# A change to a kernel

A Trainium2 kernel in Tile. Each change is traced through the code before it is run; then its result is given, and at the end why.

## The inputs

From the reference program:

~~~python
D_MODEL = 2048
BATCH = 1
SEQ = 256
DEPTH = 2
MIX_WIDTH = D_MODEL
HEAD_DIM = 128
Q_BLOCK = 128
SB_WIDTH = MIX_WIDTH // 2
SB_HEADS = SB_WIDTH // HEAD_DIM
SC_WIDTH = MIX_WIDTH - SB_WIDTH
SC_GROUPS = SC_WIDTH // HEAD_DIM
CONV_WIDTH = 3
CHUNK = 128
SG_WIDTH = MIX_WIDTH // 2
SG_GROUP_DIM = 128
SG_GROUPS = SG_WIDTH // SG_GROUP_DIM
FOX_WIDTH = MIX_WIDTH - SG_WIDTH
FOX_HEADS = FOX_WIDTH // HEAD_DIM
IN_AB = 3 * SB_WIDTH + 3 * SC_WIDTH
IN_CD = 2 * SG_WIDTH + 3 * FOX_WIDTH + FOX_HEADS
D_FF = 5632
EPS = 1e-6
kernel_name = "hybrid_stickbreak_shortconv_chunkgmlp_fox_block"
_drawn_inputs = setup_inputs
def setup_inputs(seed: int = 0) -> dict:
    key = jax.random.key(seed)
    ks = iter(jax.random.split(key, 32))
    f32 = jnp.float32
    def w(shape, fan_in):
        return jax.random.normal(next(ks), shape, f32) * (fan_in ** -0.5)
    def gain(n):
        return 1.0 + 0.02 * jax.random.normal(next(ks), (n,), f32)
    inp = {}
    inp["x"] = jax.random.normal(next(ks), (BATCH, SEQ, D_MODEL), f32)
    inp["l0_mix_norm_g"] = gain(D_MODEL)
    inp["l0_w_in"] = w((D_MODEL, IN_AB), D_MODEL)
    inp["l0_sc_conv_w"] = w((CONV_WIDTH, SC_WIDTH), CONV_WIDTH)
    inp["l0_w_out"] = w((MIX_WIDTH, D_MODEL), MIX_WIDTH)
    inp["l0_ffn_norm_g"] = gain(D_MODEL)
    inp["l0_ffn_up"] = w((D_MODEL, 2 * D_FF), D_MODEL)
    inp["l0_ffn_conv_w"] = w((CONV_WIDTH, 2 * D_FF), CONV_WIDTH)
    inp["l0_ffn_down"] = w((D_FF, D_MODEL), D_FF)
    inp["l1_mix_norm_g"] = gain(D_MODEL)
    inp["l1_w_in"] = w((D_MODEL, IN_CD), D_MODEL)
    inp["l1_fox_b_f"] = 1.0 + 0.5 * jax.random.normal(next(ks), (FOX_HEADS,), f32)
    inp["l1_sg_w"] = w((SG_GROUPS, CHUNK, CHUNK), CHUNK)
    inp["l1_sg_b"] = 1.0 + 0.1 * jax.random.normal(next(ks), (SG_GROUPS, CHUNK), f32)
    inp["l1_sg_norm_g"] = gain(SG_WIDTH)
    inp["l1_w_out"] = w((MIX_WIDTH, D_MODEL), MIX_WIDTH)
    inp["l1_ffn_norm_g"] = gain(D_MODEL)
    inp["l1_ffn_up"] = w((D_MODEL, 2 * D_FF), D_MODEL)
    inp["l1_ffn_conv_w"] = w((CONV_WIDTH, 2 * D_FF), CONV_WIDTH)
    inp["l1_ffn_down"] = w((D_FF, D_MODEL), D_FF)
    inp["final_norm_g"] = gain(D_MODEL)
    return inp
def setup_inputs(seed=0):
    import zlib
    import numpy as np
    out = dict(_drawn_inputs(seed))
    spreads = {}
    factors = {'l0_ffn_norm_g': 4.036,
     'l1_mix_norm_g': 4.796,
     'l1_sg_norm_g': 72.167,
     'l1_ffn_norm_g': 23.494,
     'final_norm_g': 23.655,
     'l1_sg_b': 2.948,
     'l1_fox_b_f': 2.993}
    for name, (base, spread) in spreads.items():
        noise = np.random.default_rng([zlib.crc32(name.encode()), seed]).standard_normal(out[name].shape)
        drawn = base * np.exp(spread * noise) if base else spread * noise
        out[name] = __import__('jax').numpy.asarray(drawn.astype(out[name].dtype))
    for name, factor in factors.items():
        out[name] = (out[name] * factor).astype(out[name].dtype)
    return out
~~~

## The kernel

This version passes the check below.

~~~python
import math
from collections import deque
from contextlib import ExitStack
import concourse.bass as bass
import concourse.tile as tile
from concourse import mybir
from concourse._compat import with_exitstack
F32 = mybir.dt.float32
F32R = mybir.dt.float32r
BF16 = mybir.dt.bfloat16
AF = mybir.ActivationFunctionType
ALU = mybir.AluOpType
AX = mybir.AxisListType
P = 128
T = 256
D = 2048
KD = D // P
DFF = 5632
HD = 128
NEG = -3.0e38
EPS = 1e-6
QSCALE = HD ** -0.5
GELU_C = math.sqrt(2.0 / math.pi)
RAW_BUFS = 5
HI_BUFS = 4
LO_BUFS = 4
ACT_BUFS = 18
T1_BUFS = 20
T2_BUFS = 4
MM_BUFS = 5
AT_BUFS = 3
HP = 400
START = [("x", 0), ("w", 0), ("x", 1), ("w", 1), ("x", 2), ("w", 2), ("x", 3), ("w", 3)]
@with_exitstack
def trunk(
    ctx: ExitStack,
    tc: tile.TileContext,
    x,
    l0_mix_norm_g,
    l0_w_in,
    l0_sc_conv_w,
    l0_w_out,
    l0_ffn_norm_g,
    l0_ffn_up,
    l0_ffn_conv_w,
    l0_ffn_down,
    l1_mix_norm_g,
    l1_w_in,
    l1_fox_b_f,
    l1_sg_w,
    l1_sg_b,
    l1_sg_norm_g,
    l1_w_out,
    l1_ffn_norm_g,
    l1_ffn_up,
    l1_ffn_conv_w,
    l1_ffn_down,
    final_norm_g,
    out,
):
    nc = tc.nc
    cp = ctx.enter_context(tc.tile_pool(name="cp", bufs=1))
    rawp = ctx.enter_context(tc.tile_pool(name="rawp", bufs=RAW_BUFS))
    hip = ctx.enter_context(tc.tile_pool(name="hip", bufs=HI_BUFS))
    lop = ctx.enter_context(tc.tile_pool(name="lop", bufs=LO_BUFS))
    actp = ctx.enter_context(tc.tile_pool(name="actp", bufs=ACT_BUFS))
    t1p = ctx.enter_context(tc.tile_pool(name="t1p", bufs=T1_BUFS))
    t2p = ctx.enter_context(tc.tile_pool(name="t2p", bufs=T2_BUFS))
    smp = ctx.enter_context(tc.tile_pool(name="smp", bufs=8))
    mmp = ctx.enter_context(tc.tile_pool(name="mmp", bufs=MM_BUFS, space=bass.MemoryType.PSUM))
    atp = ctx.enter_context(tc.tile_pool(name="atp", bufs=AT_BUFS, space=bass.MemoryType.PSUM))
    uid = [0]
    def nm(s):
        uid[0] += 1
        return f"{s}_{uid[0]}"
    def t1(s="t"):
        return t1p.tile([P, T], F32, tag="t1", name=nm(s))
    def t2(s="u"):
        return t2p.tile([P, 768], F32, tag="t2", name=nm(s))
    def at(s="at"):
        return atp.tile([P, 512], F32, tag="at", name=nm(s))
    def small(w=1):
        return smp.tile([P, 8], F32, tag="sm", name=nm("sm"))[:, :w]
    ident = cp.tile([P, P], F32, name="ident")
    nc.gpsimd.memset(ident, 1.0)
    nc.gpsimd.affine_select(out=ident, in_=ident, pattern=[[-1, P]], compare_op=ALU.is_equal,
                            fill=0.0, base=0, channel_multiplier=1)
    ones = cp.tile([P, P], F32, name="ones")
    nc.gpsimd.memset(ones, 1.0)
    nc.scalar.activation(small(2), ones[:, :2], AF.Sqrt)
    nones = cp.tile([P, P], F32, name="nones")
    nc.gpsimd.memset(nones, -1.0)
    ntri = cp.tile([P, P], F32, name="ntri")
    nc.gpsimd.affine_select(out=ntri, in_=nones, pattern=[[-1, P]], compare_op=ALU.is_ge,
                            fill=0.0, base=0, channel_multiplier=1)
    ntri_r = cp.tile([P, P], F32R, name="ntri_r")
    nc.vector.tensor_copy(ntri_r, ntri)
    nones_r = cp.tile([P, P], F32R, name="nones_r")
    nc.vector.tensor_copy(nones_r, nones)
    idb = cp.tile([P, P], BF16, name="idb")
    nc.vector.tensor_copy(idb, ident)
    m01 = cp.tile([P, P], F32, name="m01")
    nc.gpsimd.affine_select(out=m01, in_=ones, pattern=[[1, P]], compare_op=ALU.is_gt,
                            fill=0.0, base=0, channel_multiplier=-1)
    zb = cp.tile([P, P], BF16, name="zb")
    nc.gpsimd.memset(zb, 0.0)
    sb_neg = cp.tile([P, P], BF16, name="sb_neg")
    nc.gpsimd.affine_select(out=sb_neg, in_=zb, pattern=[[1, P]], compare_op=ALU.is_gt,
                            fill=NEG, base=0, channel_multiplier=-1)
    fx_neg = cp.tile([P, P], BF16, name="fx_neg")
    nc.gpsimd.affine_select(out=fx_neg, in_=zb, pattern=[[-1, P]], compare_op=ALU.is_ge,
                            fill=NEG, base=0, channel_multiplier=1)
    g0row = cp.tile([KD, P], F32, name="g0row")
    nc.scalar.dma_start(g0row, l0_mix_norm_g.rearrange("(r p) -> r p", p=P))
    NV = 4 * KD + 8 + 24
    vrow = cp.tile([NV, P], F32, name="vrow")
    g0 = cp.tile([P, KD], F32, name="g0")
    vec = cp.tile([P, NV], F32, name="vec")
    def gcol(i, kt):
        if i == 0:
            return g0[:, kt:kt + 1]
        return vec[:, (i - 1) * KD + kt:(i - 1) * KD + kt + 1]
    def sgn(g):
        return vec[:, 4 * KD + g:4 * KD + g + 1]
    def scw(k, g):
        c = 4 * KD + 8 + k * 8 + g
        return vec[:, c:c + 1]
    waiting, active, limit = deque(), [], [1]
    def tick():
        while waiting and len(active) < limit[0]:
            active.append(waiting.popleft())
        for t in list(active):
            if next(t, 0) == 0:
                active.remove(t)
    def drain():
        while waiting or active:
            tick()
    def rsqrt_of(dst, ss, scale, mk):
        v = mk()
        nc.vector.tensor_scalar(out=v, in0=ss, scalar1=scale[0], scalar2=scale[1], op0=ALU.mult, op1=ALU.add)
        s = mk()
        nc.scalar.activation(s, v, AF.Sqrt)
        r = mk()
        nc.vector.reciprocal(r, s)
        nc.vector.tensor_mul(s, r, r)
        nc.vector.tensor_mul(s, s, v)
        nc.vector.tensor_scalar(out=s, in0=s, scalar1=-0.5, scalar2=1.5, op0=ALU.mult, op1=ALU.add)
        nc.vector.tensor_mul(dst, r, s)
    res = [[cp.tile([P, 512], F32, tag=f"res{b}{g}", name=f"res{b}{g}") for g in range(4)] for b in range(2)]
    sst = cp.tile([P, 2, 4], F32, name="sst")
    rstd = cp.tile([P, T], F32, name="rstd")
    rtok = cp.tile([P, 2], F32, name="rtok")
    xg = [None] * KD
    def squares(g):
        for b in range(2):
            junk = actp.tile([P, 512], F32, tag="act", name=nm("junk"))
            nc.scalar.activation(junk, res[b][g], AF.Square, accum_out=sst[:, b, g:g + 1])
    def make_xg(src, kt, i):
        xg[kt] = cp.tile([P, 2, T], F32R, tag=f"xg{kt}", name=nm("xg"))
        nc.scalar.activation(xg[kt][:, 0, :], src, AF.Copy, scale=gcol(i, kt))
        nc.vector.scalar_tensor_tensor(out=xg[kt][:, 1, :], in0=src, scalar=gcol(i, kt),
                                       in1=xg[kt][:, 0, :].bitcast(F32), op0=ALU.mult, op1=ALU.subtract)
    def to_features(g, i):
        for n in range(4):
            px = at("px")
            for b in range(2):
                nc.tensor.transpose(px[:, b * P:(b + 1) * P], res[b][g][:, n * P:(n + 1) * P], ident)
            make_xg(px[:, :T], g * 4 + n, i)
    def norm_task(delay):
        for _ in range(delay):
            yield 1
        ss = small(2)
        nc.vector.tensor_reduce(out=ss, in_=sst, axis=AX.X, op=ALU.add)
        rsqrt_of(rtok, ss, (1.0 / D, EPS), lambda: small(2))
        yield 1
        ps = at("ss")
        for b in range(2):
            d = t1("dg")[:, :P]
            nc.vector.tensor_scalar(out=d, in0=ident, scalar1=rtok[:, b:b + 1], scalar2=None, op0=ALU.mult)
            nc.tensor.matmul(ps[:, b * P:(b + 1) * P], lhsT=ones, rhs=d, start=(b == 0), stop=True,
                             skip_group_check=True)
        nc.scalar.copy(rstd, ps[:, :T])
        yield 1
    def load(w, r0, col0, halves=False):
        raw = rawp.tile([P, 4, 512], F32, tag="raw", name=nm("raw"))
        src = w[r0:r0 + 512, col0:col0 + 512].rearrange("(k p) n -> p k n", p=P)
        if halves:
            step = 1 if halves == 2 else 2
            for k in range(0, 4, step):
                nc.sync.dma_start(raw[:, k:k + step], src[:, k:k + step])
        else:
            nc.sync.dma_start(raw, src)
        return raw
    def split(rawv, shape=(2, 512), parts=1):
        hi = hip.tile([P, *shape], F32R, tag="hi", name=nm("hi"))
        lo = lop.tile([P, *shape], F32R, tag="lo", name=nm("lo"))
        step = shape[0] // parts
        for i in range(0, shape[0], step):
            c = slice(i, i + step)
            nc.scalar.copy(hi[:, c], rawv[:, c])
            nc.vector.tensor_tensor(out=lo[:, c], in0=rawv[:, c], in1=hi[:, c].bitcast(F32), op=ALU.subtract)
        return hi, lo
    def mm2(ps, hi, lo, a, start, stop):
        nc.tensor.matmul(ps, lhsT=hi, rhs=a.rearrange("p s t -> p (s t)"), start=start, stop=False)
        nc.tensor.matmul(ps[:, :T], lhsT=lo, rhs=a[:, 0, :], start=False, stop=stop)
    def new_ps():
        return mmp.tile([P, 512], F32, tag="mm", name=nm("mm"))
    early = []
    def gemm(w, row0, col0, acts, order=None, pre=None):
        nj = len(acts) // 4
        order = order or list(range(nj))
        pss = [new_ps() for _ in range(4)]
        for j in order:
            if pre and j == 0:
                pre(0)
            by_row = pre is not None and j < 3
            raw = early[j] if pre else load(w, row0 + j * 512, col0)
            for h in range(2):
                if by_row:
                    hi, lo = split(raw[:, 2 * h:2 * h + 2, :], parts=2 if j == 0 else 1)
                    ns, ks = range(4), range(2)
                else:
                    hi, lo = split(raw[:, :, h * 256:(h + 1) * 256], (4, 256))
                    ns, ks = range(2), range(4)
                for n in ns:
                    for k in ks:
                        m, kt = (n, j * 4 + 2 * h + k) if by_row else (2 * h + n, j * 4 + k)
                        mm2(pss[m], hi[:, k, n * P:(n + 1) * P], lo[:, k, n * P:(n + 1) * P],
                            acts[kt], kt == order[0] * 4, kt == order[-1] * 4 + 3)
                tick()
                if pre and h == 0 and j < 3:
                    pre(j + 1)
        return pss
    def gemm_tok(w, row0, col0, acts, order=None):
        pss = [new_ps() for _ in range(2)]
        order = order or list(range(len(acts) // 4))
        for j in order:
            raw = load(w, row0 + j * 512, col0)
            for h in range(2):
                hi, lo = split(raw[:, 2 * h:2 * h + 2, :])
                for k in range(2):
                    kt = j * 4 + h * 2 + k
                    first, last = kt == order[0] * 4, kt == order[-1] * 4 + 3
                    for b in range(2):
                        ah = acts[kt][:, 0, b * P:(b + 1) * P]
                        al = acts[kt][:, 1, b * P:(b + 1) * P]
                        nc.tensor.matmul(pss[b], lhsT=ah, rhs=hi[:, k, :], start=first, stop=False)
                        nc.tensor.matmul(pss[b], lhsT=ah, rhs=lo[:, k, :], start=False, stop=False)
                        nc.tensor.matmul(pss[b], lhsT=al, rhs=hi[:, k, :], start=False, stop=last)
                tick()
        return pss
    def tokens_of(w, col0):
        outs = []
        for b, ps in enumerate(gemm_tok(w, 0, col0, xg)):
            y = actp.tile([P, 512], F32, tag="act", name=nm("vt"))
            nc.scalar.activation(y, ps, AF.Copy, scale=rtok[:, b:b + 1])
            outs.append(y)
        return outs
    def split_act(src):
        a = actp.tile([P, 2, T], F32R, tag="act", name=nm("act"))
        nc.scalar.copy(a[:, 0, :], src)
        nc.vector.tensor_tensor(out=a[:, 1, :], in0=src, in1=a[:, 0, :].bitcast(F32), op=ALU.subtract)
        return a
    def evac(ps, scale=None):
        y = t1("y")
        with tc.high_priority(offset=HP):
            nc.scalar.copy(y, ps[:, T:])
            nc.vector.tensor_tensor(out=y, in0=ps[:, :T], in1=y, op=ALU.add)
        if scale is None:
            nc.vector.tensor_mul(y, y, rstd)
        else:
            nc.vector.scalar_tensor_tensor(out=y, in0=y, scalar=scale, in1=rstd, op0=ALU.mult, op1=ALU.mult)
        return y
    def proj(w, col0, scale=None, pre=None):
        return [evac(ps, scale) for ps in gemm(w, 0, col0, xg, pre=pre)]
    def conv3(y, wc):
        a = t1("cv")
        nc.scalar.activation(a, y, AF.Copy, scale=wc(2))
        nc.vector.scalar_tensor_tensor(out=a[:, 1:], in0=y[:, :T - 1], scalar=wc(1), in1=a[:, 1:],
                                       op0=ALU.mult, op1=ALU.add)
        nc.vector.scalar_tensor_tensor(out=a[:, 2:], in0=y[:, :T - 2], scalar=wc(0), in1=a[:, 2:],
                                       op0=ALU.mult, op1=ALU.add)
        return a
    def add_res(w, row0, acts, done=None, order=None):
        for g in range(4):
            pss = gemm_tok(w, row0, g * 512, acts, order)
            with tc.high_priority(offset=HP):
                for b in range(2):
                    nc.vector.tensor_add(res[b][g], pss[b], res[b][g])
            if done:
                done(g)
    def to_norm(i):
        def done(g):
            squares(g)
            to_features(g, i)
        return done
    def attend(pA, pB, v, h):
        po = at("po")
        nc.tensor.matmul(po[:, :T], lhsT=v[0][:, h * P:(h + 1) * P], rhs=pA, start=True, stop=False)
        nc.tensor.matmul(po[:, P:T], lhsT=v[1][:, h * P:(h + 1) * P], rhs=pB, start=False, stop=True)
        a = actp.tile([P, 2, T], F32R, tag="act", name=nm("act"))
        nc.scalar.copy(a[:, 0, :], po[:, :T])
        nc.vector.tensor_tensor(out=a[:, 1, :], in0=po[:, :T], in1=a[:, 0, :].bitcast(F32), op=ALU.subtract)
        return a
    mm = nc.tensor.matmul
    def stick(dst, idx, qs, ks, v, h0):
        zA, zB = at("zA"), at("zB")
        A = zA.rearrange("p (h t) -> p h t", h=2)
        B = zB[:, :T].rearrange("p (h t) -> p h t", h=2)
        zB = zB[:, :T]
        flags = dict(skip_group_check=True)
        for i in range(2):
            mm(A[:, i, :], lhsT=ks[h0 + i][:, :P], rhs=qs[h0 + i], start=(i == 0), stop=True, **flags)
            mm(B[:, i, :], lhsT=ks[h0 + i][:, P:T], rhs=qs[h0 + i][:, P:T], start=(i == 0), stop=True, **flags)
        e, sp = t2("e"), t2("sp")
        mask = m01.unsqueeze(1).to_broadcast([P, 2, P])
        for z, c in ((zA, slice(0, 512)), (zB, slice(512, 768))):
            nc.scalar.activation(e[:, c], z, AF.Abs)
            nc.scalar.activation(e[:, c], e[:, c], AF.Exp, scale=-1.0)
            nc.scalar.activation(e[:, c], e[:, c], AF.Ln, bias=ones[:, 0:1])
            nc.vector.scalar_tensor_tensor(out=sp[:, c], in0=z, scalar=0.0, in1=e[:, c], op0=ALU.max, op1=ALU.add)
        spA = sp[:, :512].rearrange("p (h t) -> p h t", h=2)
        spB = sp[:, 512:].rearrange("p (h t) -> p h t", h=2)
        nc.vector.tensor_mul(spA[:, :, :P], spA[:, :, :P], mask)
        nc.vector.tensor_mul(spB, spB, mask)
        parts = []
        for c in (slice(0, 512), slice(512, 768)):
            hi = actp.tile([P, 512], F32R, tag="act", name=nm("sh"))[:, :c.stop - c.start]
            lo = actp.tile([P, 512], F32R, tag="act", name=nm("sl"))[:, :c.stop - c.start]
            nc.scalar.copy(hi, sp[:, c])
            nc.vector.tensor_tensor(out=lo, in0=sp[:, c], in1=hi.bitcast(F32), op=ALU.subtract)
            parts.append((hi, lo))
        yield 1
        yield 1
        yield 1
        yield 1
        for x_ in parts[0]:
            mm(zA, lhsT=ntri_r, rhs=x_, start=False, stop=False, **flags)
        for x_ in parts[1]:
            mm(A[:, :, P:], lhsT=nones_r, rhs=x_, start=False, stop=False, **flags)
            mm(zB, lhsT=ntri_r, rhs=x_, start=False, stop=False, **flags)
        for i in range(2):
            mm(A[:, i, :P], lhsT=idb, rhs=sb_neg, start=False, stop=True, **flags)
            mm(B[:, i, :], lhsT=idb, rhs=sb_neg, start=False, stop=True, **flags)
        nc.scalar.activation(e[:, :512], zA, AF.Exp)
        nc.scalar.activation(e[:, 512:], zB, AF.Exp)
        yield 1
        yield 1
        for i in range(2):
            dst[idx + i] = attend(e[:, i * T:(i + 1) * T], e[:, 512 + i * P:512 + (i + 1) * P], v, h0 + i)
            yield 1
    xr = x.rearrange("(b p) d -> p b d", p=P)
    for what, j in START:
        if what == "w":
            early.append(load(l0_w_in, j * 512, 0, 2 if j == 0 else j < 3))
            continue
        for b in range(2):
            nc.sync.dma_start(res[b][j], xr[:, b, j * 512:(j + 1) * 512])
    def bring_x(j):
        if j == 0:
            pv = at("pv")
            nc.tensor.transpose(pv[:, :KD], g0row, ident[:KD, :KD])
            nc.vector.tensor_copy(g0, pv[:, :KD])
        to_features(j, 0)
        squares(j)
        if j == 3:
            active.append(norm_task(1))
    def vectors():
        for i, g in enumerate([l0_ffn_norm_g, l1_mix_norm_g, l1_ffn_norm_g, final_norm_g]):
            nc.scalar.dma_start(vrow[i * KD:(i + 1) * KD, :], g.rearrange("(r p) -> r p", p=P))
        nc.scalar.dma_start(vrow[4 * KD:4 * KD + 8, :], l1_sg_norm_g.rearrange("(r p) -> r p", p=P))
        nc.scalar.dma_start(vrow[4 * KD + 8:NV, :], l0_sc_conv_w.rearrange("k (r p) -> (k r) p", p=P))
        yield 1
        yield 1
        yield 1
        pv = at("pv")
        nc.tensor.transpose(pv[:, :NV], vrow, ident[:NV, :NV])
        nc.vector.tensor_copy(vec, pv[:, :NV])
    mix = [None] * KD
    for g in range(2):
        qs = proj(l0_w_in, g * 512, QSCALE, pre=bring_x if g == 0 else None)
        if g == 0:
            waiting.append(vectors())
        ks = proj(l0_w_in, 1024 + g * 512)
        v = tokens_of(l0_w_in, 2048 + g * 512)
        if g == 0:
            nc.scalar.activation(small(2), rstd[:, :2], AF.Ln)
        for h in (0, 2):
            waiting.append(stick(mix, g * 4 + h, qs, ks, v, h))
    for g in range(2):
        gc = proj(l0_w_in, 4096 + g * 512)
        hin = proj(l0_w_in, 5120 + g * 512)
        cvs = []
        for n in range(4):
            nc.vector.tensor_mul(hin[n], hin[n], gc[n])
            cvs.append(conv3(hin[n], lambda k: scw(k, g * 4 + n)))
        gb = proj(l0_w_in, 3072 + g * 512)
        for n in range(4):
            nc.vector.tensor_mul(cvs[n], cvs[n], gb[n])
            mix[8 + g * 4 + n] = split_act(cvs[n])
    drain()
    add_res(l0_w_out, 0, mix, to_norm(1))
    active.append(norm_task(3))
    NF = DFF // P
    def conv_weights(cw, conv_w):
        rows = []
        for k in range(3):
            row = t1p.tile([P, T], F32, tag="t1", name=nm("cwr"))[:2 * NF, :P]
            nc.scalar.dma_start(row, conv_w[k].rearrange("(r p) -> r p", p=P))
            rows.append(row)
        yield 1
        yield 1
        for k in range(3):
            pt = at("cwt")
            nc.tensor.transpose(pt[:, :2 * NF], rows[k], ident[:2 * NF, :2 * NF])
            nc.scalar.copy(cw[:, k, :], pt[:, :2 * NF])
    def ffn(w_up, conv_w, w_down, done, before=lambda: None):
        cw = cp.tile([P, 3, 2 * NF], F32, tag="cw", name=nm("cw"))
        active.append(conv_weights(cw, conv_w))
        mid = {}
        def up(gi):
            sg = []
            for n, y in enumerate(proj(w_up, gi * 512)):
                c = gi * 4 + n
                a = conv3(y, lambda k: cw[:, k, c:c + 1])
                nc.scalar.activation(a, a, AF.Silu)
                sg.append(a)
            for n, y in enumerate(proj(w_up, DFF + gi * 512)):
                c = gi * 4 + n
                a = conv3(y, lambda k: cw[:, k, NF + c:NF + c + 1])
                nc.vector.tensor_mul(a, a, sg[n])
                mid[c] = split_act(a)
        chunks = [[0, 1], [2, 3], [4, 5], [6, 7], [8, 9, 10]]
        def down(ci):
            ch = chunks[ci]
            k0 = ch[0] * 4
            add_res(w_down, k0 * P, [mid[k0 + i] for i in range(4 * len(ch))],
                    done if ci == len(chunks) - 1 else None)
        for ci, ch in enumerate(chunks):
            for i, gi in enumerate(ch):
                up(gi)
                if ci > 0 and i == 1:
                    if ci == len(chunks) - 1:
                        before()
                    down(ci - 1)
        down(len(chunks) - 1)
    wT = cp.tile([P, 8, P], F32, tag="wT", name="wT")
    sgb = cp.tile([P, 8, P], F32, tag="sgb", name="sgb")
    fb = cp.tile([8, 1], F32, name="fb")
    late = {}
    limit[0] = 2
    def bring_gates():
        fraw = rawp.tile([P, 4, 512], F32, tag="raw", name="fraw")
        fr = fraw.rearrange("p a (b c) -> p (a b) c", c=P)
        nc.vector.tensor_scalar(out=fr, in0=rstd[:, :P].unsqueeze(1).to_broadcast([P, KD, P]), scalar1=0.0,
                                scalar2=None, op0=ALU.mult)
        nc.scalar.dma_start(fr[:, :, :8], l1_w_in[:, 5120:5128].rearrange("(k p) n -> p k n", p=P))
        nc.scalar.dma_start(fb, l1_fox_b_f.rearrange("(p o) -> p o", o=1))
        late["fr"] = fr
    ffn(l0_ffn_up, l0_ffn_conv_w, l0_ffn_down, to_norm(2), bring_gates)
    active.append(norm_task(3))
    def gate_weights():
        sgw = rawp.tile([P, 4, 512], F32, tag="raw", name="sgw")
        sgr = sgw.rearrange("p a b -> p (a b)")
        nc.vector.tensor_copy(sgr[:, :8], rstd[:, :8])
        nc.scalar.dma_start(sgr[:, :1024].rearrange("p (g s) -> p g s", g=8), l1_sg_w.rearrange("g t s -> t g s"))
        nc.scalar.dma_start(sgb, bass.AP(tensor=l1_sg_b.tensor, offset=l1_sg_b.offset,
                                         ap=[[0, P], [P, 8], [1, P]]))
        yield 1
        yield 1
        for g4 in range(2):
            pt = at("wt")
            for g in range(4):
                nc.tensor.transpose(pt[:, g * P:(g + 1) * P], sgr[:, (g4 * 4 + g) * P:(g4 * 4 + g + 1) * P], ident)
            w4 = wT[:, g4 * 4:g4 * 4 + 4, :]
            nc.scalar.copy(w4, pt.rearrange("p (g t) -> p g t", g=4))
            nc.gpsimd.affine_select(out=w4, in_=w4, pattern=[[0, 4], [1, P]], compare_op=ALU.is_ge,
                                    fill=0.0, base=0, channel_multiplier=-1)
            yield 1
    Lc = cp.tile([P, T], F32R, name="Lc")
    Rc = cp.tile([P, T], F32R, name="Rc")
    hsel = cp.tile([P, 8], F32, name="hsel")
    def forget():
        fr = late["fr"]
        for _ in range(8):
            yield 1
        pf = at("pf")
        for j in range(2):
            hl = hip.tile([P, 8, P], F32R, tag="hi", name=nm("fw"))
            fj = fr[:, j * 8:(j + 1) * 8, :]
            nc.scalar.copy(hl, fj)
            nc.vector.tensor_tensor(out=hl[:, :, 32:40], in0=fj[:, :, :8], in1=hl[:, :, :8].bitcast(F32),
                                    op=ALU.subtract)
            for k in range(8):
                kt = j * 8 + k
                nc.tensor.matmul(pf, lhsT=hl[:, k, :], rhs=xg[kt].rearrange("p s t -> p (s t)"),
                                 start=(kt == 0), stop=(kt == KD - 1))
            yield 1
        ft = t1("ft")[:8, :]
        nc.scalar.copy(ft, pf[32:40, :T])
        nc.vector.tensor_tensor(out=ft, in0=pf[:8, T:], in1=ft, op=ALU.add)
        nc.vector.tensor_tensor(out=ft, in0=pf[:8, :T], in1=ft, op=ALU.add)
        nc.vector.tensor_tensor(out=ft, in0=ft, in1=rstd[:8, :], op=ALU.mult)
        nc.vector.tensor_scalar(out=ft, in0=ft, scalar1=fb, scalar2=None, op0=ALU.add)
        fe = t1("fe")[:8, :]
        nc.scalar.activation(small(2), rstd[:, :2], AF.Ln)
        nc.scalar.activation(fe, ft, AF.Abs)
        nc.scalar.activation(fe, fe, AF.Exp, scale=-1.0)
        nc.scalar.activation(fe, fe, AF.Ln, bias=ones[:8, 0:1])
        nc.vector.scalar_tensor_tensor(out=ft, in0=ft, scalar=0.0, in1=fe, op0=ALU.min, op1=ALU.subtract)
        nc.gpsimd.memset(fe, 0.0)
        cT = t1("cT")[:8, :]
        nc.vector.tensor_tensor_scan(out=cT, data0=ft, data1=fe, initial=0.0, op0=ALU.add, op1=ALU.add)
        nc.gpsimd.memset(Lc.bitcast(F32), 1.0)
        nc.gpsimd.memset(Rc.bitcast(F32), 1.0)
        nc.scalar.copy(Lc[0:8, :], cT)
        ch = Lc[0:8, :].bitcast(F32)
        nc.vector.tensor_tensor(out=Lc[32:40, :], in0=cT, in1=ch, op=ALU.subtract)
        nc.scalar.activation(Rc[64:72, :], cT, AF.Copy, scale=-1.0)
        nc.vector.tensor_tensor(out=Rc[96:104, :], in0=ch, in1=cT, op=ALU.subtract)
        nc.vector.tensor_add(hsel, ident[:, 0:8], ident[:, 32:40])
        nc.vector.tensor_add(hsel, hsel, ident[:, 64:72])
        nc.vector.tensor_add(hsel, hsel, ident[:, 96:104])
    def fox(dst, idx, hh, qT, kT, v, h):
        L = t1p.tile([P, T], F32R, tag="t1", name=nm("L"))
        nc.scalar.activation(L, Lc.bitcast(F32), AF.Copy, scale=hsel[:, hh:hh + 1])
        yield 1
        s = at("s")
        A, B = s[:, 0:T], s[:, T:384]
        mm(A, lhsT=qT[:, P:T], rhs=kT, start=True, stop=False, skip_group_check=True)
        mm(B, lhsT=qT[:, :P], rhs=kT[:, :P], start=False, stop=False, skip_group_check=True)
        mm(A, lhsT=L[:, P:T], rhs=Rc, start=False, stop=False, skip_group_check=True)
        mm(B, lhsT=L[:, :P], rhs=Rc[:, :P], start=False, stop=False, skip_group_check=True)
        mm(A[:, P:T], lhsT=idb, rhs=fx_neg, start=False, stop=True, skip_group_check=True)
        mm(B, lhsT=idb, rhs=fx_neg, start=False, stop=True, skip_group_check=True)
        m = small(2)
        nc.vector.tensor_reduce(out=m[:, 0:1], in_=A, axis=AX.X, op=ALU.max)
        nc.vector.tensor_reduce(out=m[:, 1:2], in_=B, axis=AX.X, op=ALU.max)
        nm_ = small(2)
        nc.vector.tensor_scalar(out=nm_, in0=m, scalar1=-1.0, scalar2=None, op0=ALU.mult)
        p = t2("p")[:, :384]
        rs = small(2)
        nc.scalar.activation(p[:, :T], A, AF.Exp, bias=nm_[:, 0:1], accum_out=rs[:, 0:1])
        nc.scalar.activation(p[:, T:384], B, AF.Exp, bias=nm_[:, 1:2], accum_out=rs[:, 1:2])
        ri = small(2)
        nc.vector.reciprocal(ri, rs)
        nc.vector.tensor_scalar(out=p[:, :T], in0=p[:, :T], scalar1=ri[:, 0:1], scalar2=None, op0=ALU.mult)
        nc.vector.tensor_scalar(out=p[:, T:384], in0=p[:, T:384], scalar1=ri[:, 1:2], scalar2=None, op0=ALU.mult)
        yield 1
        yield 1
        yield 1
        pt = at("ptr")
        nc.tensor.transpose(pt[:, :P], p[:, T:384], ident)
        nc.tensor.transpose(pt[:, P:T], p[:, :P], ident)
        nc.tensor.transpose(pt[:, T:384], p[:, P:T], ident)
        pT = t2("pT")[:, :384]
        nc.vector.tensor_copy(pT, pt[:, :384])
        yield 1
        dst[idx] = attend(pT[:, :T], pT[:, T:384], v, h)
    def gelu2(y, a):
        nc.scalar.activation(a, y, AF.Square)
        nc.vector.tensor_scalar(out=a, in0=a, scalar1=0.044715, scalar2=1.0, op0=ALU.mult, op1=ALU.add)
        nc.vector.tensor_mul(a, a, y)
        nc.scalar.activation(a, a, AF.Tanh, scale=GELU_C)
        nc.vector.scalar_tensor_tensor(out=a, in0=a, scalar=1.0, in1=y, op0=ALU.add, op1=ALU.mult)
    mix = [None] * KD
    active.append(gate_weights())
    active.append(forget())
    vtok = {}
    mv = cp.tile([P, 2, 2], F32, name="mv")
    lr = cp.tile([P, 2], F32, name="lr")
    st = cp.tile([P, 2, 2, 6], F32, name="st")
    def vnorm():
        for b in range(2):
            nc.vector.bn_aggr(out=mv[:, b, :], in_=st[:, b])
        rsqrt_of(lr, mv[:, :, 1], (1.0, 4.0 * EPS), lambda: small(2))
        for b in range(2):
            for g in range(2):
                nc.vector.tensor_scalar(out=vtok[b, g], in0=vtok[b, g], scalar1=mv[:, b, 0:1],
                                        scalar2=lr[:, b:b + 1], op0=ALU.subtract, op1=ALU.mult)
    for g in range(2):
        qs = proj(l1_w_in, 2048 + g * 512, QSCALE)
        ks = proj(l1_w_in, 3072 + g * 512)
        v = tokens_of(l1_w_in, 4096 + g * 512)
        for h in range(4):
            waiting.append(fox(mix, 8 + g * 4 + h, g * 4 + h, qs[h], ks[h], v, h))
    for g in range(2):
        vs = tokens_of(l1_w_in, 1024 + g * 512)
        for b in range(2):
            o = actp.tile([P, 512], F32, tag="act", name=nm("gv"))
            vtok[b, g] = o
            gelu2(vs[b], o)
            nc.vector.bn_stats(out=st[:, b, g, :], in_=o)
    vnorm()
    for g in range(2):
        us = proj(l1_w_in, g * 512)
        for n in range(4):
            c = g * 4 + n
            gu = t1("gu")
            gelu2(us[n], gu)
            def mixer(c=c, gu=gu):
                pm = at("pm")
                for b in range(2):
                    nc.tensor.matmul(pm[:, b * P:(b + 1) * P], lhsT=vtok[b, c // 4][:, c % 4 * P:(c % 4 + 1) * P], rhs=wT[:, c, :],
                                     start=(b == 0), stop=True, skip_group_check=True)
                y = t1("cy")
                for b in range(2):
                    nc.vector.scalar_tensor_tensor(out=y[:, b * P:(b + 1) * P], in0=pm[:, b * P:(b + 1) * P],
                                                   scalar=sgn(c), in1=sgb[:, c, :], op0=ALU.mult, op1=ALU.add)
                nc.vector.scalar_tensor_tensor(out=y, in0=y, scalar=0.5, in1=gu, op0=ALU.mult, op1=ALU.mult)
                return split_act(y)
            mix[c] = mixer()
    drain()
    add_res(l1_w_out, 0, mix, to_norm(3), [2, 3, 0, 1])
    active.append(norm_task(3))
    gfin = []
    def bring_final_gain():
        for i, tag in enumerate(("wT", "sgb")):
            t = cp.tile([P, 8, P], F32, tag=tag, name=nm("gfin"))
            t = t.rearrange("p a b -> p (a b)")
            nc.scalar.dma_start(t, bass.AP(tensor=final_norm_g.tensor, offset=final_norm_g.offset + i * 1024,
                                           ap=[[0, P], [1, 1024]]))
            gfin.append(t)
    def final(g):
        if g == 2:
            nc.scalar.activation(small(2), sst[:, 0, :2], AF.Sqrt)
        squares(g)
        for b in range(2):
            nc.vector.tensor_mul(res[b][g], res[b][g], gfin[g // 2][:, g % 2 * 512:(g % 2 + 1) * 512])
    ffn(l1_ffn_up, l1_ffn_conv_w, l1_ffn_down, final, bring_final_gain)
    ss = small(2)
    nc.vector.tensor_reduce(out=ss, in_=sst, axis=AX.X, op=ALU.add)
    rt = small(2)
    rsqrt_of(rt, ss, (1.0 / D, EPS), lambda: small(2))
    outr = out.rearrange("(b p) d -> p b d", p=P)
    for g in range(4):
        for b in range(2):
            r = res[b][g]
            if b == 0:
                nc.vector.tensor_scalar(out=r, in0=r, scalar1=rt[:, b:b + 1], scalar2=None, op0=ALU.mult)
            else:
                nc.scalar.activation(r, r, AF.Copy, scale=rt[:, b:b + 1])
            (nc.sync if b == 0 else nc.scalar).dma_start(outr[:, b, g * 512:(g + 1) * 512], r)
_INS = [
    "x", "l0_mix_norm_g", "l0_w_in", "l0_sc_conv_w", "l0_w_out", "l0_ffn_norm_g", "l0_ffn_up",
    "l0_ffn_conv_w", "l0_ffn_down", "l1_mix_norm_g", "l1_w_in", "l1_fox_b_f", "l1_sg_w", "l1_sg_b",
    "l1_sg_norm_g", "l1_w_out", "l1_ffn_norm_g", "l1_ffn_up", "l1_ffn_conv_w", "l1_ffn_down",
    "final_norm_g",
]
def kernel(**inputs):
    import numpy as _np
    import concourse.bacc as _bacc
    from concourse.bass_utils import run_bass_kernel_spmd as _run
    nc = _bacc.Bacc("TRN2", target_bir_lowering=False, num_devices=1)
    arrays, args = {}, []
    for name in _INS:
        a = _np.ascontiguousarray(inputs[name])
        if name == "x":
            a = a.reshape(T, D)
        arrays[f"in_{name}_dram"] = a
        args.append(nc.dram_tensor(f"in_{name}_dram", a.shape, mybir.dt.from_np(a.dtype), kind="ExternalInput").ap())
    args.append(nc.dram_tensor("out_0_dram", (T, D), F32, kind="ExternalOutput").ap())
    with tile.TileContext(nc, schedule_with_timeline_sim=True) as tc:
        trunk(tc, *args)
    r = _run(nc, [arrays], core_ids=[0])
    return r.results[0]["out_0_dram"].reshape(1, T, D)
~~~

## The check

Each version is built for the chip and then run in the instruction-level simulator with its race detector on. The run must end, and the outputs must be finite and agree with the reference within bounds. A version can fail by a data race, a semaphore race, a deadlock, NaN or inf, wrong values, a read of memory that it has not written, or a refusal by the build. The simulator fills memory that was never written with NaN and refuses most reads of bytes that still belong to an earlier tile. Tile gives a tile its slot at its first write; tiles of one tag take their slots in the order in which the code first writes them, while other ready work may be reordered; a deadlock over slots is found when the kernel is built.

## Change 1, to the kernel above

~~~diff
--- before.py
+++ after.py
@@ -30,7 +30,6 @@
 MM_BUFS = 5
 AT_BUFS = 3
 HP = 400
-START = [("x", 0), ("w", 0), ("x", 1), ("w", 1), ("x", 2), ("w", 2), ("x", 3), ("w", 3)]
 @with_exitstack
 def trunk(
     ctx: ExitStack,
@@ -111,7 +110,6 @@
     nc.gpsimd.affine_select(out=fx_neg, in_=zb, pattern=[[-1, P]], compare_op=ALU.is_ge,
                             fill=NEG, base=0, channel_multiplier=1)
     g0row = cp.tile([KD, P], F32, name="g0row")
-    nc.scalar.dma_start(g0row, l0_mix_norm_g.rearrange("(r p) -> r p", p=P))
     NV = 4 * KD + 8 + 24
     vrow = cp.tile([NV, P], F32, name="vrow")
     g0 = cp.tile([P, KD], F32, name="g0")
@@ -146,13 +144,14 @@
         nc.vector.tensor_mul(s, s, v)
         nc.vector.tensor_scalar(out=s, in0=s, scalar1=-0.5, scalar2=1.5, op0=ALU.mult, op1=ALU.add)
         nc.vector.tensor_mul(dst, r, s)
-    res = [[cp.tile([P, 512], F32, tag=f"res{b}{g}", name=f"res{b}{g}") for g in range(4)] for b in range(2)]
+    rest = [cp.tile([P, 2, 512], F32, tag=f"res{g}", name=f"res{g}") for g in range(4)]
+    res = [[rest[g][:, b, :] for g in range(4)] for b in range(2)]
     sst = cp.tile([P, 2, 4], F32, name="sst")
     rstd = cp.tile([P, T], F32, name="rstd")
     rtok = cp.tile([P, 2], F32, name="rtok")
     xg = [None] * KD
-    def squares(g):
-        for b in range(2):
+    def squares(g, blocks=(0, 1)):
+        for b in blocks:
             junk = actp.tile([P, 512], F32, tag="act", name=nm("junk"))
             nc.scalar.activation(junk, res[b][g], AF.Square, accum_out=sst[:, b, g:g + 1])
     def make_xg(src, kt, i):
@@ -160,12 +159,19 @@
         nc.scalar.activation(xg[kt][:, 0, :], src, AF.Copy, scale=gcol(i, kt))
         nc.vector.scalar_tensor_tensor(out=xg[kt][:, 1, :], in0=src, scalar=gcol(i, kt),
                                        in1=xg[kt][:, 0, :].bitcast(F32), op0=ALU.mult, op1=ALU.subtract)
+    def transposed(g):
+        pieces = []
+        for n in range(4):
+            if n % 2 == 0:
+                px = at("px")
+            piece = px[:, n % 2 * T:(n % 2 + 1) * T]
+            for b in range(2):
+                nc.tensor.transpose(piece[:, b * P:(b + 1) * P], res[b][g][:, n * P:(n + 1) * P], ident)
+            pieces.append(piece)
+        return pieces
     def to_features(g, i):
-        for n in range(4):
-            px = at("px")
-            for b in range(2):
-                nc.tensor.transpose(px[:, b * P:(b + 1) * P], res[b][g][:, n * P:(n + 1) * P], ident)
-            make_xg(px[:, :T], g * 4 + n, i)
+        for n, piece in enumerate(transposed(g)):
+            make_xg(piece, g * 4 + n, i)
     def norm_task(delay):
         for _ in range(delay):
             yield 1
@@ -181,15 +187,11 @@
                              skip_group_check=True)
         nc.scalar.copy(rstd, ps[:, :T])
         yield 1
-    def load(w, r0, col0, halves=False):
+    def load(w, r0, col0, pieces=((0, 4),), eng=None):
         raw = rawp.tile([P, 4, 512], F32, tag="raw", name=nm("raw"))
         src = w[r0:r0 + 512, col0:col0 + 512].rearrange("(k p) n -> p k n", p=P)
-        if halves:
-            step = 1 if halves == 2 else 2
-            for k in range(0, 4, step):
-                nc.sync.dma_start(raw[:, k:k + step], src[:, k:k + step])
-        else:
-            nc.sync.dma_start(raw, src)
+        for k0, k1 in pieces:
+            (eng or nc.sync).dma_start(raw[:, k0:k1], src[:, k0:k1])
         return raw
     def split(rawv, shape=(2, 512), parts=1):
         hi = hip.tile([P, *shape], F32R, tag="hi", name=nm("hi"))
@@ -205,19 +207,37 @@
         nc.tensor.matmul(ps[:, :T], lhsT=lo, rhs=a[:, 0, :], start=False, stop=stop)
     def new_ps():
         return mmp.tile([P, 512], F32, tag="mm", name=nm("mm"))
-    early = []
+    def first_rows(pss, raw, pre):
+        pieces = transposed(0)
+        for k in range(4):
+            make_xg(pieces[k], k, 0)
+            if k % 2 == 0:
+                hi = hip.tile([P, 2, 512], F32R, tag="hi", name=nm("hi"))
+                lo = lop.tile([P, 2, 512], F32R, tag="lo", name=nm("lo"))
+            h, l = hi[:, k % 2], lo[:, k % 2]
+            nc.scalar.copy(h, raw[:, k])
+            nc.vector.tensor_tensor(out=l, in0=raw[:, k], in1=h.bitcast(F32), op=ALU.subtract)
+            for n in range(4):
+                nc.tensor.matmul(pss[n], lhsT=h[:, n * P:(n + 1) * P], rhs=xg[k].rearrange("p s t -> p (s t)"),
+                                 start=(k == 0), stop=False)
+            for n in range(4):
+                nc.tensor.matmul(pss[n][:, :T], lhsT=l[:, n * P:(n + 1) * P], rhs=xg[k][:, 0, :],
+                                 start=False, stop=False)
+            if k == 1:
+                pre(1)
     def gemm(w, row0, col0, acts, order=None, pre=None):
         nj = len(acts) // 4
         order = order or list(range(nj))
         pss = [new_ps() for _ in range(4)]
         for j in order:
             if pre and j == 0:
-                pre(0)
+                first_rows(pss, early[0], pre)
+                continue
             by_row = pre is not None and j < 3
             raw = early[j] if pre else load(w, row0 + j * 512, col0)
             for h in range(2):
                 if by_row:
-                    hi, lo = split(raw[:, 2 * h:2 * h + 2, :], parts=2 if j == 0 else 1)
+                    hi, lo = split(raw[:, 2 * h:2 * h + 2, :])
                     ns, ks = range(4), range(2)
                 else:
                     hi, lo = split(raw[:, :, h * 256:(h + 1) * 256], (4, 256))
@@ -249,6 +269,20 @@
                         nc.tensor.matmul(pss[b], lhsT=al, rhs=hi[:, k, :], start=False, stop=last)
                 tick()
         return pss
+    def gemm_by_block(w, row0, col0, acts, done):
+        parts = []
+        for j in range(len(acts) // 4):
+            raw = load(w, row0 + j * 512, col0)
+            parts += [split(raw[:, 2 * h:2 * h + 2, :]) for h in range(2)]
+        for b in range(2):
+            ps = new_ps()
+            for kt, act in enumerate(acts):
+                hi, lo = (t[:, kt % 2, :] for t in parts[kt // 2])
+                ah, al = (act[:, s_, b * P:(b + 1) * P] for s_ in range(2))
+                nc.tensor.matmul(ps, lhsT=ah, rhs=hi, start=(kt == 0), stop=False)
+                nc.tensor.matmul(ps, lhsT=ah, rhs=lo, start=False, stop=False)
+                nc.tensor.matmul(ps, lhsT=al, rhs=hi, start=False, stop=(kt == len(acts) - 1))
+            done(b, ps)
     def tokens_of(w, col0):
         outs = []
         for b, ps in enumerate(gemm_tok(w, 0, col0, xg)):
@@ -281,8 +315,11 @@
         nc.vector.scalar_tensor_tensor(out=a[:, 2:], in0=y[:, :T - 2], scalar=wc(0), in1=a[:, 2:],
                                        op0=ALU.mult, op1=ALU.add)
         return a
-    def add_res(w, row0, acts, done=None, order=None):
+    def add_res(w, row0, acts, done=None, order=None, tail=None):
         for g in range(4):
+            if tail and g == 3:
+                gemm_by_block(w, row0, g * 512, acts, tail)
+                return
             pss = gemm_tok(w, row0, g * 512, acts, order)
             with tc.high_priority(offset=HP):
                 for b in range(2):
@@ -350,22 +387,26 @@
             dst[idx + i] = attend(e[:, i * T:(i + 1) * T], e[:, 512 + i * P:512 + (i + 1) * P], v, h0 + i)
             yield 1
     xr = x.rearrange("(b p) d -> p b d", p=P)
-    for what, j in START:
-        if what == "w":
-            early.append(load(l0_w_in, j * 512, 0, 2 if j == 0 else j < 3))
-            continue
-        for b in range(2):
-            nc.sync.dma_start(res[b][j], xr[:, b, j * 512:(j + 1) * 512])
+    nc.scalar.dma_start(g0row, l0_mix_norm_g.rearrange("(r p) -> r p", p=P))
+    early = [load(l0_w_in, 0, 0, ((0, 1), (1, 2), (2, 4)), nc.scalar)]
+    for j in range(4):
+        nc.sync.dma_start(rest[j], xr[:, :, j * 512:(j + 1) * 512])
+        if j:
+            early.append(load(l0_w_in, j * 512, 0, ((0, 2), (2, 4)) if j < 3 else ((0, 4),)))
+    pv0 = at("pv")
+    nc.tensor.transpose(pv0[:, :KD], g0row, ident[:KD, :KD])
+    nc.vector.tensor_copy(g0, pv0[:, :KD])
+    def row_sums():
+        for g in range(4):
+            squares(g)
+            yield 1
+        yield from norm_task(0)
     def bring_x(j):
-        if j == 0:
-            pv = at("pv")
-            nc.tensor.transpose(pv[:, :KD], g0row, ident[:KD, :KD])
-            nc.vector.tensor_copy(g0, pv[:, :KD])
         to_features(j, 0)
-        squares(j)
-        if j == 3:
-            active.append(norm_task(1))
+        if j == 1:
+            active.append(row_sums())
     def vectors():
+        nc.vector.tensor_copy(vrow, rstd[:NV, :P])
         for i, g in enumerate([l0_ffn_norm_g, l1_mix_norm_g, l1_ffn_norm_g, final_norm_g]):
             nc.scalar.dma_start(vrow[i * KD:(i + 1) * KD, :], g.rearrange("(r p) -> r p", p=P))
         nc.scalar.dma_start(vrow[4 * KD:4 * KD + 8, :], l1_sg_norm_g.rearrange("(r p) -> r p", p=P))
@@ -414,7 +455,7 @@
             pt = at("cwt")
             nc.tensor.transpose(pt[:, :2 * NF], rows[k], ident[:2 * NF, :2 * NF])
             nc.scalar.copy(cw[:, k, :], pt[:, :2 * NF])
-    def ffn(w_up, conv_w, w_down, done, before=lambda: None):
+    def ffn(w_up, conv_w, w_down, done, before=lambda: None, tail=None):
         cw = cp.tile([P, 3, 2 * NF], F32, tag="cw", name=nm("cw"))
         active.append(conv_weights(cw, conv_w))
         mid = {}
@@ -430,16 +471,17 @@
                 a = conv3(y, lambda k: cw[:, k, NF + c:NF + c + 1])
                 nc.vector.tensor_mul(a, a, sg[n])
                 mid[c] = split_act(a)
-        chunks = [[0, 1], [2, 3], [4, 5], [6, 7], [8, 9, 10]]
+        chunks = [[0, 1], [2, 3], [4, 5], [6, 7, 8], [9, 10]] if tail else [[0, 1], [2, 3], [4, 5], [6, 7], [8, 9, 10]]
         def down(ci):
             ch = chunks[ci]
             k0 = ch[0] * 4
+            last = ci == len(chunks) - 1
             add_res(w_down, k0 * P, [mid[k0 + i] for i in range(4 * len(ch))],
-                    done if ci == len(chunks) - 1 else None)
+                    done if last else None, tail=tail if last else None)
         for ci, ch in enumerate(chunks):
             for i, gi in enumerate(ch):
                 up(gi)
-                if ci > 0 and i == 1:
+                if ci > 0 and i == (0 if len(chunks[ci - 1]) > 2 else 1):
                     if ci == len(chunks) - 1:
                         before()
                     down(ci - 1)
@@ -455,6 +497,7 @@
         nc.vector.tensor_scalar(out=fr, in0=rstd[:, :P].unsqueeze(1).to_broadcast([P, KD, P]), scalar1=0.0,
                                 scalar2=None, op0=ALU.mult)
         nc.scalar.dma_start(fr[:, :, :8], l1_w_in[:, 5120:5128].rearrange("(k p) n -> p k n", p=P))
+        nc.vector.tensor_copy(fb, rstd[:8, :1])
         nc.scalar.dma_start(fb, l1_fox_b_f.rearrange("(p o) -> p o", o=1))
         late["fr"] = fr
     ffn(l0_ffn_up, l0_ffn_conv_w, l0_ffn_down, to_norm(2), bring_gates)
@@ -463,6 +506,7 @@
         sgw = rawp.tile([P, 4, 512], F32, tag="raw", name="sgw")
         sgr = sgw.rearrange("p a b -> p (a b)")
         nc.vector.tensor_copy(sgr[:, :8], rstd[:, :8])
+        nc.vector.tensor_copy(sgb[:, 0, :8], rstd[:, :8])
         nc.scalar.dma_start(sgr[:, :1024].rearrange("p (g s) -> p g s", g=8), l1_sg_w.rearrange("g t s -> t g s"))
         nc.scalar.dma_start(sgb, bass.AP(tensor=l1_sg_b.tensor, offset=l1_sg_b.offset,
                                          ap=[[0, P], [P, 8], [1, P]]))
@@ -621,26 +665,40 @@
             nc.scalar.dma_start(t, bass.AP(tensor=final_norm_g.tensor, offset=final_norm_g.offset + i * 1024,
                                            ap=[[0, P], [1, 1024]]))
             gfin.append(t)
+    part = cp.tile([P, 2], F32, name="part")
+    def gained(g, b):
+        nc.vector.tensor_mul(res[b][g], res[b][g], gfin[g // 2][:, g % 2 * 512:(g % 2 + 1) * 512])
     def final(g):
-        if g == 2:
+        if g == 1:
             nc.scalar.activation(small(2), sst[:, 0, :2], AF.Sqrt)
         squares(g)
         for b in range(2):
-            nc.vector.tensor_mul(res[b][g], res[b][g], gfin[g // 2][:, g % 2 * 512:(g % 2 + 1) * 512])
-    ffn(l1_ffn_up, l1_ffn_conv_w, l1_ffn_down, final, bring_final_gain)
-    ss = small(2)
-    nc.vector.tensor_reduce(out=ss, in_=sst, axis=AX.X, op=ALU.add)
-    rt = small(2)
-    rsqrt_of(rt, ss, (1.0 / D, EPS), lambda: small(2))
+            gained(g, b)
+        if g == 2:
+            nc.vector.tensor_reduce(out=part, in_=sst[:, :, :3], axis=AX.X, op=ALU.add)
+            nc.vector.tensor_scalar(out=part, in0=part, scalar1=1.0 / D, scalar2=EPS, op0=ALU.mult, op1=ALU.add)
     outr = out.rearrange("(b p) d -> p b d", p=P)
-    for g in range(4):
-        for b in range(2):
-            r = res[b][g]
-            if b == 0:
-                nc.vector.tensor_scalar(out=r, in0=r, scalar1=rt[:, b:b + 1], scalar2=None, op0=ALU.mult)
-            else:
-                nc.scalar.activation(r, r, AF.Copy, scale=rt[:, b:b + 1])
-            (nc.sync if b == 0 else nc.scalar).dma_start(outr[:, b, g * 512:(g + 1) * 512], r)
+    def leave(b, ps):
+        with tc.high_priority(offset=HP):
+            nc.vector.tensor_add(res[b][3], ps, res[b][3])
+            squares(3, (b,))
+            gained(3, b)
+            v, s, r, q = (small() for _ in range(4))
+            nc.vector.scalar_tensor_tensor(out=v, in0=sst[:, b, 3:4], scalar=1.0 / D, in1=part[:, b:b + 1],
+                                           op0=ALU.mult, op1=ALU.add)
+            nc.scalar.activation(s, v, AF.Sqrt)
+            nc.vector.reciprocal(r, s)
+            nc.vector.scalar_tensor_tensor(out=q, in0=r, scalar=v, in1=r, op0=ALU.mult, op1=ALU.mult)
+            nc.vector.tensor_scalar(out=q, in0=q, scalar1=-0.5, scalar2=1.5, op0=ALU.mult, op1=ALU.add)
+            nc.vector.tensor_mul(q, q, r)
+            for g in range(4):
+                y = res[b][g]
+                if g == 1:
+                    nc.scalar.activation(y, y, AF.Copy, scale=q)
+                else:
+                    nc.vector.tensor_scalar(out=y, in0=y, scalar1=q, scalar2=None, op0=ALU.mult)
+                (nc.scalar if g == 1 else nc.sync).dma_start(outr[:, b, g * 512:(g + 1) * 512], y)
+    ffn(l1_ffn_up, l1_ffn_conv_w, l1_ffn_down, final, bring_final_gain, leave)
 _INS = [
     "x", "l0_mix_norm_g", "l0_w_in", "l0_sc_conv_w", "l0_w_out", "l0_ffn_norm_g", "l0_ffn_up",
     "l0_ffn_conv_w", "l0_ffn_down", "l1_mix_norm_g", "l1_w_in", "l1_fox_b_f", "l1_sg_w", "l1_sg_b",
~~~

### Trace

1. Hunks, in order.
- `START` goes. The `g0row` DMA moves below, next to the early loads.
- Eight `res` tiles become four `rest` tiles `[P, 2, 512]`, with `res[b][g]` as slices. `squares` gains `blocks`.
- `transposed(g)` packs two features' transposes into one `at` bank. `to_features` uses it.
- `load` takes `pieces` and `eng`.
- `first_rows` replaces trip j = 0 of the first `gemm`.
- `gemm_by_block` is a block-by-block product for the last output group. It uses tags `hi`, `lo`, `raw`, `mm`.
- The start of the kernel is reordered: `pv0` writes `g0`, and `row_sums` takes over the squares and the norm.
- `vrow`, `fb`, `sgb` get a VectorE write from `rstd` before their DMAs.
- `ffn` takes `tail`, with other chunks and another condition for `down`.
- The ending becomes `part`, `gained`, `final`, `leave`.

2. Space. The only new tile is `part`, 8 bytes (32 padded); four 4096-byte `rest` tiles equal eight of 2048. In bytes:
- Rotating pools: raw 40960, hi 16384, lo 16384, act 36864, t1 20480, t2 12288, sm 256. Sum 143616.
- `cp`: constants 4608, `g0row`/`vrow`/`g0`/`vec` 1472, rest 16384, xg 32768, rstd 1024, cw 1056, `wT`+`sgb` 8192, `Lc`+`Rc` 2048. With 32-byte rounding, sst, rtok, fb, hsel, mv, lr, st and part add 320. Sum 67872.
- The total is 211488. The Trainium skill's SBUF page puts about 208 KiB (212992) at a kernel's disposal, so roughly 1.5 KB remains. PSUM stays at 5 + 3 = 8 banks.

3. Is `rstd` written before `evac` reads it? Trip j = 0 now does `continue` with no `tick`, so fewer ticks exist. `pre(1)` inside `first_rows` appends `row_sums`. Ticks come at j = 1, 2, 3, two each: six. Ticks 1 to 4 run `squares(0..3)`; tick 5 runs `norm_task(0)` to its first yield (rtok); tick 6 emits the matmuls and `nc.scalar.copy(rstd, ps[:, :T])`. The count is exactly enough: the first `evac` is traced after tick 6. `squares(3)` at tick 4 reads `rest[3]`, whose DMA was traced earlier.

4. When does `vectors()` read `rstd`? Tick 7, in the `ks` gemm, removes `row_sums`; with `limit` 1, tick 8 activates `vectors`. `tensor_copy(vrow, rstd[:NV, :P])` has shape [96, 128] on both sides and `rstd` is written. The DMAs then cover rows 0–63, 64–71 and 72–95, so no filler survives.

5. `early` is now assigned in the body after `gemm` is defined. It is a closure variable of `trunk` and is bound before the first `proj`. Index 0 is the scalar-queue load and 1..3 are appended for j = 1..3; four of five `raw` slots are held. Pieces (0,1),(1,2),(2,4) cover all four rows.

6. Could the three `at` slots jam in `first_rows`? pv0 takes slot A, px0a B, px0b C. At k = 1, `pre(1)` needs two more while px0b still awaits `make_xg(2)` and `make_xg(3)`. px1a takes A, freed by the copy into `g0`. px1b takes B, whose readers `make_xg(0)` and `make_xg(1)` are both emitted before `pre(1)`. Neither needs later PE work. `pre(2)` then follows the reads of C. Every needed release is earlier in the trace.

7. Four transposes share one px bank, and ScalarE and VectorE both read it. The collision hazard of the Trainium skill's PSUM page is per bank and quadrant. Each px is a single tile, so Tile serializes accesses by different engines to that bank. Transposes accumulate nothing, so bits cleared in the bank cost nothing.

8. Accumulation in `first_rows`. Each `pss[n]` has its own bank. At k = 0 the high product starts all 512 columns; the low product adds into `:T`. For j = 1..3, `kt == 0` is never true, so nothing restarts; kt = 15 stops. `xg[0..3]` come from `make_xg`, and 4..7, 8..11, 12..15 from `pre(1)`, `pre(2)` (in j = 1) and `pre(3)` (in j = 2), all before use. Inside each `hi`/`lo` tile both halves are written before the matmuls that read them.

9. Chunks with a tail: [0,1],[2,3],[4,5],[6,7,8],[9,10]. At ci = 1, 2, 3 the previous length is 2, so `down` runs at i = 1. At ci = 4 the previous length is 3, so after `up(9)` come `before()` and `down(3)`; then `up(10)` and `down(4)`. Every chunk goes down once. Peak `mid` in the act pool: 8 + 8 = 16 at `down(2)`, then 12 + 4 = 16 at `down(3)`, under 18. `down(3)` calls no `done`, so no junk tile is needed then. Layer 0 keeps its lists and its i = 1 condition.

10. `gemm_by_block`, with 8 acts: two raws, and four `hi` and four `lo` tiles, exactly the sizes of the `hi` and `lo` pools, held through both blocks. Does anything request a fifth? Nothing afterwards splits, and earlier holders are read by matmuls already traced. `parts[kt // 2]` at kt = 5 is index 2, which is j = 1, h = 0, row 1: correct. Each block's `ps` starts at kt = 0 and stops at 7.

11. `leave`. `add_res` runs `final` for g = 0, 1, 2, then returns after the tail at g = 3, so `part` holds (sum of three)/D + EPS before `leave(0)`. v = sst3/D + part is the right mean. q = r·v·r, then 1.5 − 0.5q, times r: the previous Newton step. Could column 3 be stale? `squares(3, (b,))` writes `sst[:, b, 3:4]` after the residual add and before the v read on the same tile; `gained(3, b)` follows the squares. Blocks b = 0 and 1 touch separate slices. The four small tiles per block fill eight `sm` slots in all, and earlier ones have finished readers. All new scalars are `[P, 1]`, in SBUF, starting at partition 0. All eight output pieces are sent, each after its own scaling, which Tile's semaphores order.

12. The fillers for `fb` ([8, 1]) and `sgb` ([P, 8]) match in shape. The DMAs overwrite both tiles completely, with the write-after-write tracked on the tile. `bring_final_gain` still precedes `down(3)`, so `gfin` exists before `final(0)`.

13. Weighing: no fault was found. The riskiest new access is the read of `rstd` after only six ticks, closed by tick 6 reaching `nc.scalar.copy(rstd, ps[:, :T])`; next is the full `hi`/`lo` hold, closed by the absence of any later request. The version is expected to pass, with residual doubt over the builder's slot handling.

Verdict before the run: it passes the check (chance of passing: 88 in 100).

### Result

The version passed the check.

## Why change 1 passed

A near version read memory that it had not written, or went out of bounds:

~~~text
RuntimeError: Attempt to read data for sbuf tensor rstd_123 (id: 27) accessed memory that's uninitialized
~~~

From that version to this one:

~~~diff
--- before.py
+++ after.py
@@ -398,5 +398,4 @@
     nc.vector.tensor_copy(g0, pv0[:, :KD])
     def row_sums():
-        yield 1
         for g in range(4):
             squares(g)
~~~

The place most easily broken is the first read of `rstd`. The first `gemm` now skips `tick()` for j = 0 through `continue`, so only j = 1, 2, 3 tick, twice each: six. `pre(1)` in `first_rows` appends `row_sums()` before any of them. Ticks 1 to 4 run `squares(0)` to `squares(3)`. Tick 5 enters `yield from norm_task(0)` and stops at its first yield. Tick 6 issues `nc.scalar.copy(rstd, ps[:, :T])`. `proj` then calls `evac`, whose `scalar_tensor_tensor` takes `in1=rstd`. The count is exact.

The near version had one more `yield 1` at the head of `row_sums`. Every stage slips one tick, so the copy falls on tick 7, inside the next `proj`, after the four `evac` calls of the query projection. Those reads stand before any write, and ordering derived from code order has no producer to wait for. The message names `rstd_123` as uninitialized. It does not name the reading instruction; the first `evac` is the likely one. `vectors()` starts at tick 8 in this version and at tick 9 in the near version, after the write in both.

The deciding rule is the checker's refusal to read unwritten memory, shown by the message; the tick count comes from the code. What the near version would compute on a chip was not run.

The trace in hindsight. The forecast was right. Step 3 decided it: six ticks, `squares` on 1 to 4, `rtok` on 5, the `rstd` copy on 6, "exactly enough". Recounting gives the same, and the near version confirms that one further yield breaks it. Step 13 also named this read as the riskiest access. The recounts of 211488 bytes, the 16-tile `mid` peaks, the four `hi` and four `lo` tiles and the eight small tiles all agree with the code. The pass settles the doubt over slot handling in step 13 for this build. No step rested on left-out lines.

To carry over. When a change removes `tick()` calls or moves a generator task, count the ticks left before the first traced read of what the task writes, and count the yields before that write.
